# A change to a kernel

A Trainium2 kernel in raw Bass. Each change is traced through the code before it is run; then its result is given, and at the end why.

## The inputs

From the reference program:

~~~python
D_MODEL = 1024
BATCH = 1
SEQ = 512
DEPTH = 1
MEM_LEN = 256
ROPE_THETA = 10000.0
EPS = 1e-6
Q_BLOCK = 128
DSA_HEADS = 8
DSA_HEAD_DIM = 64
IDX_HEADS = 8
IDX_DIM = 64
TOPK_MAX = 256
MLA_HEADS = 8
MLA_NOPE = 64
MLA_ROPE = 32
MLA_QK = MLA_NOPE + MLA_ROPE
MLA_V = 64
MLA_Q_RANK = 256
MLA_KV_RANK = 128
MEM_HEADS = 4
MEM_HEAD_DIM = 64
N_GROUPS = 4
EXPERTS_PER_GROUP = 4
N_EXPERTS = N_GROUPS * EXPERTS_PER_GROUP
TOPK_IN_GROUP = 2
D_EXPERT = 256
DSA_WIDTH = DSA_HEADS * DSA_HEAD_DIM
MLA_WIDTH = MLA_HEADS * MLA_V
IN_SIZES = (DSA_WIDTH, DSA_HEAD_DIM, DSA_HEAD_DIM, IDX_HEADS * IDX_DIM, IDX_DIM, IDX_HEADS,
            MLA_Q_RANK, MLA_KV_RANK, MLA_ROPE, D_MODEL, D_MODEL)
IN_OFFSETS = tuple(int(v) for v in np.cumsum(IN_SIZES)[:-1])
N_IN = int(sum(IN_SIZES))
DEPTH_2 = 2
HEAD_DIM = 64
ROPE_DIM = HEAD_DIM // 4
ROPE_THETA_2 = 500000.0
FOX_HEADS = D_MODEL // (2 * HEAD_DIM)
NSA_HEADS = D_MODEL // (2 * HEAD_DIM)
NSA_KV_GROUPS = 2
CMP_BLOCK = 32
def setup_inputs(seed=0):
    out = dict(first_inputs(seed))
    for name, value in second_inputs(seed + 1).items():
        if name != "x":
            out[name + "_2"] = value
    return out
def setup_inputs(seed=0):
    import zlib
    import numpy as np
    out = dict(_drawn_inputs(seed))
    spreads = {}
    factors = {'dsa_q_norm_g': 8.0,
     'dsa_k_norm_g': 5.503,
     'mla_cq_norm_g': 7.129,
     'mla_ckv_norm_g': 7.236,
     'mla_q_norm_g': 8.0,
     'mla_k_norm_g': 7.876,
     'mem_x_norm_g': 5.473,
     'mem_q_norm_g': 7.843,
     'mem_k_norm_g': 8.0,
     'ev_cmp_pos_k_2': 200.0,
     'ev_cmp_pos_v_2': 78.064,
     'od_lambda_2': 8.0,
     'od_subln_g_2': 200.0,
     'moe_norm_g': 7.529,
     'moe_expert_bias': 8.0,
     'sandwich_g_2': 3.141,
     'mem_norm_g_2': 20.501}
    for name, (base, spread) in spreads.items():
        noise = np.random.default_rng([zlib.crc32(name.encode()), seed]).standard_normal(out[name].shape)
        drawn = base * np.exp(spread * noise) if base else spread * noise
        out[name] = __import__('jax').numpy.asarray(drawn.astype(out[name].dtype))
    for name, factor in factors.items():
        out[name] = (out[name] * factor).astype(out[name].dtype)
    return out
~~~

## The kernel

This version passes the check below. Parts that the changes do not touch are left out, as marked.

~~~python
import math
from collections import deque
from contextlib import ExitStack
import numpy as np
import concourse.bass as bass
import concourse.mybir as mybir
from concourse.alu_op_type import AluOpType as ALU
F32 = mybir.dt.float32
F32R = mybir.dt.float32r
I32 = mybir.dt.int32
ACT = mybir.ActivationFunctionType
AX = mybir.AxisListType.X
T = 512
NQ = 4
D = 1024
DC = 8
EPS = 1e-6
NEG = -1e30
LOWEST = -3e38
LAM_INIT = 0.8 - 0.6 * math.exp(-0.3)
# ... lines 21 to 27 stand in the diff
NTA = 4
NTD = 2
NBANK = 7
AMID = 2
NSA = 3
NSD = 4
A_Q, A_K, A_V, A_IQ, A_IK, A_IW, A_CQ, A_CKV, A_KPE, A_GD, A_GM = (
    0, 512, 576, 640, 1152, 1216, 1224, 1480, 1608, 1640, 2664)
(E_FQ, E_FK, E_FV, E_FL, E_NQ, E_KC, E_VC, E_KS, E_VS, E_KW, E_VW, E_GL) = (
    0, 512, 1024, 1536, 1544, 2056, 2184, 2312, 2440, 2568, 2696, 2824)
def cols(a, b):
    return tuple(range(a, b))
SPREAD = (*range(8), *range(16, 40), *range(8, 16), *range(40, 64))
def spread_cols(a, b):
    return tuple(h + k for h in range(a, b, 64) for k in SPREAD)
def chunked(v):
    return np.ascontiguousarray(v.reshape(-1, 128).T)
def column(*parts):
    out = np.zeros((128, 1), np.float32)
    at = 0
    for p in parts:
        if isinstance(p, int):
            at += p
            continue
        out[at:at + len(p), 0] = p
        at += len(p)
    return out
SMALL = [
    ("g_attn", 8, lambda a: chunked(a["attn_norm_g"][0])),
    ("g_q", 1, lambda a: column(a["dsa_q_norm_g"][0], a["dsa_q_norm_g"][0])),
    ("g_k", 1, lambda a: column(a["dsa_k_norm_g"][0], a["dsa_k_norm_g"][0])),
    ("g_cq", 2, lambda a: chunked(a["mla_cq_norm_g"][0])),
    ("g_ckv", 1, lambda a: chunked(a["mla_ckv_norm_g"][0])),
    ("g_mqn", 1, lambda a: column(*[a["mla_q_norm_g"][0][0:64]] * 2)),
    ("g_mqr", 1, lambda a: column(*[a["mla_q_norm_g"][0][64:96]] * 4)),
    ("g_mkn", 1, lambda a: column(*[a["mla_k_norm_g"][0][0:64]] * 2)),
    ("g_mk", 1, lambda a: column(a["mla_k_norm_g"][0])),
    ("g_memx", 8, lambda a: chunked(a["mem_x_norm_g"][0])),
    ("g_mem", 8, lambda a: chunked(a["mem_norm_g"][0])),
    ("g_memq", 1, lambda a: column(a["mem_q_norm_g"][0], a["mem_q_norm_g"][0])),
    ("g_memk", 1, lambda a: column(a["mem_k_norm_g"][0], a["mem_k_norm_g"][0])),
    ("g_moe", 8, lambda a: chunked(a["moe_norm_g"][0])),
    ("w_router", 160, lambda a: np.concatenate([a["moe_w_group"][0], a["moe_w_expert"][0]], axis=1)
        .reshape(8, 128, 20).transpose(1, 0, 2).reshape(128, 160)),
    ("e_bias", 16, lambda a: np.broadcast_to(a["moe_expert_bias"][0], (128, 16))),
    ("sand", 96, lambda a: np.concatenate([chunked(a["sandwich_g_2"][l, j]) for l in range(2) for j in range(6)], axis=1)),
    ("g_mem2", 16, lambda a: np.concatenate([chunked(a["mem_norm_g_2"][l]) for l in range(2)], axis=1)),
    ("f_bias", 1, lambda a: column(*[a["ev_fox_fbias_2"][0]] * 2, 48, *[a["ev_fox_fbias_2"][0]] * 2)),
    ("pos_k", 32, lambda a: np.concatenate([a["ev_cmp_pos_k_2"][0].T[SPREAD, :]] * 2, axis=0)),
    ("pos_v", 32, lambda a: np.concatenate([a["ev_cmp_pos_v_2"][0].T] * 2, axis=0)),
    ("w2_k", 64, lambda a: a["ev_cmp_w2_k_2"][0][:, SPREAD]),
    ("w2_v", 64, lambda a: a["ev_cmp_w2_v_2"][0]),
    ("lambda", 256, lambda a: np.broadcast_to(a["od_lambda_2"][0].reshape(256), (128, 256))),
    ("g_sub", 1, lambda a: chunked(a["od_subln_g_2"][0])),
]
SMALL_AT = {}
NSMALL = 0
for _name, _n, _ in SMALL:
    SMALL_AT[_name] = (NSMALL, _n)
    NSMALL += _n
def rotation(n, heads, half):
    m = np.zeros((128, 128), np.float32)
    for h0 in range(0, n, heads):
        for i in range(half):
            m[h0 + half + i, h0 + i] = -1.0
            m[h0 + i, h0 + half + i] = 1.0
    return m
def shape_constants():
    ident = np.eye(128, dtype=np.float32)
    blk = np.zeros((128, 128), np.float32)
    blk[:64, :64] = 1.0
    blk[64:, 64:] = 1.0
    blk4 = np.zeros((128, 4), np.float32)
    blk4[np.arange(128), np.arange(128) // 32] = 1.0
    tri = np.zeros((128, 512), np.float32)
    k = np.arange(128)
    tri[:, 384:] = np.where(k[None, :] <= k[:, None], 0.0, NEG)
    q = np.arange(T).reshape(NQ, 128)
    cmp_end = np.arange(NCMP) * 16 + 31
    cm = np.where(cmp_end[None, None, :] <= q.T[:, :, None], 0.0, NEG).astype(np.float32)
# ... lines 108 to 143 left out
class Plan:
# ... lines 145 to 154 left out
    def tables(self):
# ... lines 156 to 160 left out
        self.at_raw, self.raw_before = rotation_of([RAW_X if r else RAW for r in self.routed])
        halves = [m for m in range(self.n_tiles) if self.split[m]]
        slots, before = rotation_of([HALVES_X if self.routed[m] else HALVES for m in halves])
        self.half = dict(zip(halves, slots))
        self.before = {m: None if b is None else halves[b] for m, b in zip(halves, before)}
# ... lines 166 to 172 left out
    def reachable(self, n, m):
        half, raw = self.before.get(n), self.raw_before[n]
        if self.routed[n] and m < self.first_routed:
            return False
        return (half is None or half < m) and (raw is None or self.split[raw] or raw < m)
def rotation_of(sizes):
    users, slots, before = {}, [], []
# ... lines 180 to 182 left out
        before.append(users.get(i))
        users[i] = n
    return slots, before
class Side:
    def __init__(self, name, plan, e, pools=()):
        self.name, self.plan, self.e = name, plan, e
        self.count, self.seen, self.last = {}, {}, None
        self.pools = {p: deque((i, ()) for i in range(n)) for p, n in pools}
        self.next_split, self.next_block, self.steps = 0, 0, 0
        self.beside = iter(())
    def done(self, *key):
        if not key:
            self.steps += 1
            key = ("step", self.name, self.steps)
        name = f"{SAME.get(key[0], key[0])}_{self.name}"
        self.count[name] = self.count.get(name, 0) + 1
        self.plan.at[key] = (name, self.count[name])
        self.last = key
        return self.plan.sem(name), 1
    def landing(self, name, *key):
        self.count[name] = self.count.get(name, 0) + 16
        self.plan.at[key] = (name, self.count[name])
        self.last = key
        return self.plan.sem(name), 16
    def alias(self, *key):
        if self.last in self.plan.at:
            self.plan.at[key] = self.plan.at[self.last]
    def wait_ge(self, *key):
        key = key or self.last
        if key not in self.plan.at:
            assert self.plan.dry, key
            return
        name, value = self.plan.at[key]
        if value > self.seen.get(name, 0):
            self.seen[name] = value
            self.e.wait_ge(self.plan.sem(name), value)
    def take(self, pool, *key):
        i, after = self.pools[pool].popleft()
        for k in after:
            self.wait_ge(*k)
        self.plan.slot[key] = i
        return i
    def give(self, pool, key, *after):
        self.pools[pool].append((self.plan.slot[key], after))
    def give_next(self, pool, key, *after):
        self.pools[pool].appendleft((self.plan.slot[key], after))
    def set_apart(self, pool, other, n):
        self.pools[other] = deque(self.pools[pool].popleft() for _ in range(n))
    def put_back(self, pool, other):
        self.pools[pool].extend(self.pools.pop(other))
    def tick(self, n=1):
        for _ in range(n):
            next(self.beside, None)
    def flush(self):
        for _ in self.beside:
            pass
def bc(ap, n):
    return ap.unsqueeze(2).broadcast_to([ap.shape[0], ap.shape[1], n])
def by_tile(ap, n):
    return ap.rearrange("p (i m) -> p i m", i=n)
class Kernel:
    def __init__(self, nc, ctx, dram):
        self.nc, self.dram = nc, dram
        self.plan = Plan(nc, ctx)
        def sb(name, shape, dt=F32):
            return ctx.enter_context(nc.sbuf_tensor(name, shape, dt))
        self.xT = sb("xT", [128, DC, T])
        with ExitStack() as own:
            self.hh = own.enter_context(nc.sbuf_tensor("hh", [128, DC, T], F32R))
        self.S_h = sb("S_h", [128, DC, T])
        with ExitStack() as own:
            self.hl = own.enter_context(nc.sbuf_tensor("hl", [128, DC, T], F32R))
        self.S_l = sb("S_l", [128, DC, T])
        self.raw = sb("raw", [128, RAW, 1024])
        self.wh = sb("wh", [128, HALVES, 1024], F32R)
        self.wl = sb("wl", [128, HALVES, 1024], F32R)
        with ExitStack() as own:
            self.act = own.enter_context(nc.sbuf_tensor("act", [128, 32, T], F32R))
            self.Y = own.enter_context(nc.sbuf_tensor("Y", [128, DC, T], F32))
            self.wr = own.enter_context(nc.sbuf_tensor("wr", [128, 2, 160], F32R))
# ... lines 263 to 269 stand in the diff
            self.rows = ob("rows", [128, NQ * ROW])
            self.Xb = ob("Xb", [128, 2, ROW])
            self.aT = ob("aT", [128, 2, 2, 2, 128], F32R)
            self.acts = ob("acts", [128, 2, 256])
            self.below = ob("below", [128, 128])
            self.identr = ob("identr", [128, 128], F32R)
        self.area = sb("area", [128, 24, T])
        self.S = sb("Sb", [128, 2, NQ, T])
        self.PT = sb("PT", [128, NQ, T])
        self.PTf = self.PT[:, :, :].rearrange("p a b -> p (a b)")
        self.O = sb("O", [128, NQ, T])
        self.sel = sb("sel", [128, 3, T])
        self.tab = sb("tab", [128, 4, T])
        self.ta = sb("ta", [128, NTA, T])
        self.td = sb("td", [128, NTD, T])
        self.small = sb("small", [128, NSMALL])
        self.const = sb("const", [128, NCONST])
        self.R = sb("R", [128, T])
        self.rt = sb("rt", [128, NQ])
        self.et = sb("et", [128, NQ])
        self.stat = sb("stat", [128, NSA + NSD, 32])
        self.mis = sb("mis", [128, 512])
        self.banks = [ctx.enter_context(nc.psum_tensor(f"ps{i}", [128, T], F32))[:, :] for i in range(8)]
        self.ACC = self.banks[NBANK]
        self.ident, self.ones, self.blk = self.cs("ident"), self.cs("ones"), self.cs("blk")
        self.eps = self.cs("eps")
    def sm(self, name, j=0, n=1, rows=slice(0, 128)):
        a = SMALL_AT[name][0] + j
        return self.small[rows, a:a + n]
    def cs(self, name, j=0, n=None, rows=slice(0, 128)):
        a, w = CONST_AT[name]
# ... lines 301 to 306 stand in the diff
        return (self.wh[:, i, :], self.wl[:, i, :]) if i < HALVES else (self.wh_x[:, i - HALVES, :],
                                                                       self.wl_x[:, i - HALVES, :])
    def bank(self, *key):
        return self.banks[self.plan.slot.get(key, 0)]
    def tan(self, *key):
        return self.ta[:, self.plan.slot.get(key, 0), :]
    def tdn(self, *key):
        return self.td[:, self.plan.slot.get(key, 0), :]
    def st_a(self, *key):
        return self.stat[:, self.plan.slot.get(key, 0), :]
    def st_d(self, *key):
        return self.stat[:, NSA + self.plan.slot.get(key, 0), :]
    def h(self, st):
        return [(self.hh[:, k, :], self.hl[:, k, :], [("hi", st, k), ("lo", st, k)]) for k in range(DC)]
    def parts(self, hi, lo, n, *key):
        return [(self.act[:, hi + c, :], self.act[:, lo + c, :], [("hi", *key, c), ("lo", *key, c)]) for c in range(n)]
    def tri(self, i):
        return self.cs("tri", 384 - 128 * i, 128 * (i + 1))
def weights_sp(K, me):
    plan, at, group = K.plan, 0, {}
    for m in range(plan.n_tiles):
        b = plan.raw_before[m]
        if b is None:
            if plan.at_raw[m] >= RAW:
                me.wait_ge("end", "pe", ("matt", "mem0"))
        elif plan.split[b]:
            me.wait_ge("wh", b)
            me.wait_ge("wl", b)
        else:
            me.wait_ge("wused", b)
        if plan.routed[m]:
            g, n = plan.routed[m]
            if g >= 4 and g not in group and not plan.dry:
                me.wait_ge("route", "groups")
                group[g] = me.e.value_load(K.group_of[0:1, g - 4:g - 3], min_val=0, max_val=3)
            src = K.dram["d_moe"][g % 4, n, :, :]
            if g in group:
                src = K.dram["d_moe"][bass.ds(group[g], 1), n:n + 1, :, :].rearrange("a b p c -> (a b p) c")
# ... lines 345 to 351 stand in the diff
        split_to(K, me, K.plan.reach[K.plan.tile[key] if key else 0])
def split_to(K, me, last):
    plan = K.plan
    while me.next_split <= last:
        m = me.next_split
        me.next_split += 1
        if not plan.split[m]:
            continue
        raw, (hi, lo) = K.raw_tile(m), K.halves(m)
        if me.name == "act":
            me.wait_ge("raw", m)
            free_half(K, me, m)
            me.e.activation(hi, raw, ACT.Copy).then_inc(*me.done("wh", m))
        elif me.name == ("pool" if (m % 2 or m in plan.low_pool) and not plan.routed[m] else "dve"):
            me.wait_ge("raw", m)
            free_half(K, me, m)
            me.wait_ge("wh", m)
            me.e.tensor_tensor(lo, raw, hi.bitcast(F32), ALU.subtract).then_inc(*me.done("wl", m))
def free_half(K, me, m):
    if K.plan.before[m] is not None:
        me.wait_ge("wused", K.plan.before[m])
    elif K.plan.half[m] >= HALVES:
        me.wait_ge("end", "pe", ("matt", "mem0"))
def block(K, me, split, key):
    plan = K.plan
    if plan.dry:
        while plan.blocks and len(plan.blocks) % 8 and plan.blocks[-1][0] != split:
            plan.blocks.append((plan.blocks[-1][0], None))
        plan.blocks.append((split, key))
        return len(plan.blocks) - 1
    while plan.blocks[me.next_block] != (split, key):
        me.next_block += 1
    me.next_block += 1
    return me.next_block - 1
def padded(K, b):
    end = b + 1
    while end % 8 and end < len(K.plan.blocks) and K.plan.blocks[end][1] is None:
        end += 1
    return end % 8 == 0 or end == len(K.plan.blocks)
def raw_of(K, tile):
    return K.raw[:, 0, :] if K.plan.dry else K.raw_tile(tile)
def halves_of_tile(K, tile):
    return (K.wh[:, 0, :], K.wl[:, 0, :]) if K.plan.dry else K.halves(tile)
def keep_warm(K, me, key, bank):
    for _ in range(K.warm.get(key, 0)):
        me.e.matmul(bank[:, 0:128], K.ones, K.ones, start=True, stop=True)
def linear(K, me, key, name, layer, columns, src, m=128, n=T, row0=0, after=None, pool="ps", amid=None):
    bank = K.banks[me.take(pool, *key)]
    keep_warm(K, me, key, bank)
    for k, (hi, lo, ready) in enumerate(src):
        b = block(K, me, lo is not None, (name, layer, row0 + 128 * k, columns))
        tile, c = b // 8, slice(b % 8 * 128, b % 8 * 128 + m)
        last, end = k == len(src) - 1, padded(K, b) and not K.plan.dry
        for r in ready:
            me.wait_ge(*r)
        if lo is None:
            me.wait_ge("raw", tile)
            mm = me.e.matmul(bank[0:m, 0:n], raw_of(K, tile)[:, c], hi, start=k == 0, stop=last)
        else:
            me.wait_ge("wh", tile)
            me.wait_ge("wl", tile)
            wh, wl = halves_of_tile(K, tile)
            me.e.matmul(bank[0:m, 0:n], wh[:, c], hi, start=k == 0, stop=False)
            me.e.matmul(bank[0:m, 0:n], wh[:, c], lo, start=False, stop=False)
            mm = me.e.matmul(bank[0:m, 0:n], wl[:, c], hi, start=False, stop=last)
        if end:
            mm.then_inc(*me.done("wused", tile))
        if amid and k == AMID:
            norm_spread_pe(K, me, amid)
        if last:
            K.plan.tile[key] = tile
            if end:
                me.alias(*key)
            else:
                mm.then_inc(*me.done("mm", *key))
                me.alias(*key)
    if after is not None:
        me.give(pool, key, *after)
    return bank
def linear_group(K, me, specs, src, norm=None):
# ... lines 432 to 434 left out
    for k, (hi, lo, ready) in enumerate(src):
# ... lines 436 to 454 left out
        for bank, (b, end), (key, name, layer, columns, m) in zip(banks, blocks, specs):
# ... lines 456 to 460 left out
            elif last:
# ... lines 462 to 465 left out
def column_sums(K, me, acc, sq, key, first, last, rows=128, ncol=T, nh=1):
# ... lines 467 to 476 left out
def spread_root(K, me, key, s, inv, after, rows=128, ncol=T, nh=1):
# ... lines 478 to 490 left out
LAST_ADDED = {"n0": 3, "n1": 6, "n2": 6, "n3": 6, "n5": 5, "n6": 6, "n8": 5, ("y", "x4"): 6, ("y", "x7"): 6,
              ("y", ("ffn", 0)): 5, ("y", ("ffn", 1)): 5, ("y", "x5"): 5, ("y", "x8"): 5, "n4": 3, "n7": 3}
def summed_tiles(st):
# ... lines 494 to 497 left out
    return [7, 0] if st in ("n3", "n6") else [0, 7]
def tile_sum(st, k):
    return ("ss", st) if k == summed_tiles(st)[-1] else ("ssk", st, k)
def squares_act(K, me, st, k, src, *ready):
# ... lines 502 to 507 left out
    elif k:
# ... lines 509 to 520 left out
    order = summed_tiles(st)
# ... lines 522 to 534 left out
def root_act(K, me, st, acc, summed, width, ncol=T, nh=1):
# ... lines 536 to 538 left out
    me.e.activation(s, summed_columns(acc, ncol, nh), ACT.Sqrt, bias=K.eps, scale=1.0 / width).then_inc(*me.done("root", st))
    me.give("sa", ("stat", st), ("bc", st))
def root_dve(K, me, st, ncol=T, nh=1):
# ... lines 542 to 544 left out
def chunk_act(K, me, st, k, *ready):
# ... lines 546 to 548 left out
    if st != "n0":
        me.wait_ge("hfree", st)
# ... lines 551 to 621 left out
def heads_pe(K, me, st, weight, src, items, norm, group, done=False, values=None):
# ... lines 623 to 639 left out
    if own_norm:
# ... lines 641 to 644 left out
        elif not values:
# ... lines 646 to 665 left out
def heads_act(K, me, st, items, norm, group, done=False, lag=2):
# ... lines 667 to 692 left out
def scaled_var_dve(K, me, st, acc, norm, width, nh=1):
# ... lines 694 to 704 left out
def scaled_root_act(K, me, st, nh=1, late=None):
# ... lines 706 to 729 left out
def heads_dve(K, me, st, items, norm, group, done=False, lag=2, hold=0):
# ... lines 731 to 734 left out
    for step in range(n_ + 3):
# ... lines 736 to 739 left out
        if 0 <= n < n_:
# ... lines 741 to 755 left out
            elif it["norm"]:
# ... lines 757 to 771 left out
def heads_pool(K, me, st, items, lag=2):
# ... lines 773 to 780 left out
def values_turn_pe(K, me, st, items, n, ntile, pool="ps"):
# ... lines 782 to 788 left out
def values_pe(K, me, st, items, ntile=NQ, ticks=0):
# ... lines 790 to 806 left out
def values_act(K, me, st, items, ntile=NQ, ticks=0):
# ... lines 808 to 815 left out
def values_out_dve(K, me, st, items, n, ntile, norm=None):
    m = items[n]["m"]
    dst, src = items[n]["dst"], by_tile(K.bank("turn", st, n)[:, 0:m * ntile], ntile)
# ... lines 819 to 831 left out
def values_dve(K, me, st, items, ntile=NQ, ticks=0, norm=None):
# ... lines 833 to 840 left out
def values_pool(K, me, st, items, ticks=0):
# ... lines 842 to 896 left out
def turned_at(K, a, it, p, h, pk):
# ... lines 898 to 900 left out
    elif h == 0:
        at = (0, 512, 896)[pk]
    elif pk == 0:
# ... lines 904 to 972 left out
def attention_pool(K, me, a, items, ticks=0):
# ... lines 974 to 1057 left out
def attention_pe(K, me, a, items, ticks=0):
# ... lines 1059 to 1073 left out
def attention_act(K, me, a, items, first=(), pt_first=(), ticks=0, finish=None):
# ... lines 1075 to 1090 left out
def attention_dve(K, me, a, items, first=(), pt_first=(), ticks=0, values=None, finish=None):
# ... lines 1092 to 1123 left out
def whole_at(K, it):
    return (K.S_l if it["add"] else K.O)[:, it["c"], :]
# ... lines 1126 to 1136 left out
    K.o_last[c] = key
# ... lines 1138 to 1143 left out
def whole_out(K, me, st, at, ready, war):
    for c in range(4):
        if me.name == ("pool" if c % 2 else "dve"):
# ... lines 1147 to 1149 left out
            me.e.tensor_copy(K.area[:, at + c, :], K.O[:, c, :]).then_inc(*me.done("whole", st, c))
def halves_of(K, me, st, c, hi, lo, src, ready, war, eng):
# ... lines 1152 to 1156 left out
    elif me.name == eng:
# ... lines 1158 to 1166 left out
def angle_table(K, me, tb, j, pos, scratch, free, war=()):
# ... lines 1168 to 1236 left out
def head_sums(K, me, acc, sq, key, column, ones, first=False, last=False, rows=slice(0, 128)):
# ... lines 1238 to 1249 left out
def latent_pe(K, me):
    for c in range(4):
        linear(K, me, ("L", "kn", c), "mla_w_ukv", 0, K.c_kn[c], K.src_kv, 128, after=[("raw", "kn", c)])
# ... lines 1253 to 1289 left out
def square_of(K, me, key, src, summed, rows=slice(0, 128)):
# ... lines 1291 to 1293 left out
def heads_root_act(K, me, st, scale=1.0):
# ... lines 1295 to 1297 left out
def latent_act(K, me):
    me.wait_ge("tok", "idx", 0)
    square_of(K, me, ("kpe",), K.common, ("ss", "kpe"), COMMON)
    for c in range(4):
        me.wait_ge("L", "kn", c)
        square_of(K, me, ("kn", c), K.bank("L", "kn", c), ("ss", "kn", c))
        for g in range(2):
            rows = slice(64 * g, 64 * g + 64)
            me.e.activation(K.k_head[2 * c + g][0:64, :], K.bank("L", "kn", c)[rows, :], ACT.Copy,
                            scale=K.sm("g_mkn", rows=rows)).then_inc(*me.done("raw", "kn", c))
# ... lines 1308 to 1330 left out
def keys_dve(K, me, n):
    me.wait_ge("bc", "mlak", n)
    me.wait_ge("raw", "kn", n // 2)
# ... lines 1334 to 1399 left out
def mixer_tables(K):
    a, O = K.area, K.O
    K.early_gates = (2, 3, 5, 6, 8, 9, 11, 12, 14, 15)
    K.g_idx, K.g_lat, K.g_mla, K.g_ka, K.g_dsa = (2, 3), 5, (None, 6, None, 8, None, 9, None, 11), 12, (14, None, 15)
    K.gate_dve = (14, 15)
# ... lines 1405 to 1408 left out
    K.gate_home = {2: a[:, 16, :], 3: a[:, 17, :], 5: a[:, 18, :], 14: a[:, 0, :], 15: a[:, 1, :]}
    K.gate_war = {2: [], 3: [], 5: [], 14: [("end", "pe", "mla_att")], 15: [("end", "pe", "mla_att")]}
    K.i_idx = [item(cols(A_IW, A_IW + 8) + (None,) * 56 + cols(A_KPE, A_KPE + 32), a[0:96, 19, :], 96, m=96),
               item(cols(A_IK, A_IK + 64) * 2, a[:, 4, :], rope=0)]
    K.i_idx += [item(cols(A_IQ + 128 * c, A_IQ + 128 * c + 128), a[:, c, :], rope=0) for c in range(4)]
    late = K.mis[:, 160:192]
    K.i_qa = [item(cols(A_Q + 128 * c, A_Q + 128 * c + 128), a[:, 20 + c, :], norm=(2, 64, K.sm("g_q")), rope=0,
                   late=(late[:, 8 * c:8 * c + 8], 64 ** -0.5)) for c in range(4)]
# ... lines 1417 to 1421 left out
    K.late_mla, K.src_q, K.src_kv = late, src_q, src_kv
    K.q_head, K.k_head = ([a[:, n + h, :] for h in range(8)] for n in (0, 8))
    K.common = a[COMMON, 19, :]
    K.qr = [K.S[:, 0, 2 + r, :] for r in range(2)]
    K.c_kn = [cols(256 * c, 256 * c + 64) + cols(256 * c + 128, 256 * c + 192) for c in range(4)]
    K.c_qn = [cols(192 * c, 192 * c + 64) + cols(192 * c + 96, 192 * c + 160) for c in range(4)]
    K.c_qr = [sum((cols(96 * (4 * r + h) + 64, 96 * (4 * r + h) + 96) for h in ORDER), ()) for r in range(2)]
    vb = a[:, 16:20, :]
    K.i_vb = [dict(weight="mla_w_ukv", cols=cols(256 * c + 64, 256 * c + 128) + cols(256 * c + 192, 256 * c + 256),
                   src=src_kv, m=128, dst=vb[:, :, 128 * c:128 * c + 128],
                   war=[("kr", 7)] + [("spilled", m) for m in (2, 3, 5)]) for c in range(4)]
    K.i_mla_att = [causal(K.q_head[n][0:96, :], K.k_head[n][0:96, :], 96 ** -0.5, lambda j, n=n: vb[:, j, 64 * n:64 * n + 64],
                          [("qn", n // 2), ("tok", "mlar", 1 + n // 4), ("keys", n)], [("val", "vb", n // 2)], n // 2, K.tri,
                          war=[("end", "pe", "vb")], late=late[:, 8 * (n // 2):8 * (n // 2) + 8],
                          late_tok=[("late", "mlaq")]) for n in range(8)]
    war = [("end", "pe", "mla_att")]
    K.i_ka = [item(cols(A_K, A_K + 64) * 2, a[:, 4, :], norm=(2, 64, K.sm("g_k")), rope=0, war=war)]
    dv = a[:, 5, 0:256].rearrange("p (i m) -> p i m", i=NQ)
    K.i_dv = [dict(weight="w_in", cols=cols(A_V, A_V + 64), src=K.h("n0"), m=64, dst=dv, war=war)]
    def dsa_mask(i):
        return K.tri(0) if i == 0 else K.sel[:, i - 1, 0:128 * (i + 1)]
    K.i_dsa = []
    for n in range(8):
        rows = slice(64 * (n % 2), 64 * (n % 2) + 64)
        K.i_dsa.append(causal(a[rows, 20 + n // 2, :], a[rows, 4, :], 64 ** -0.5, lambda j: dv[:, j, :],
                              [("tok", "qa", n // 2), ("tok", "ka", 0)], [("val", "dv", 0)], n // 2, dsa_mask,
                              late=late_qa[:, 8 * (n // 2):8 * (n // 2) + 8], late_tok=[("late", ("qa", n // 2))],
                              mask_tok=[("mask", i) for i in range(1, NQ)], war=[("whole", "ob", c) for c in range(4)]))
# ... lines 1450 to 1478 left out
def gate_spilled_act(K, me, m):
    src = K.gate_home[m] if m in K.gate_home else K.tan("kept", m)
# ... lines 1481 to 1484 left out
    me.e.dma_start(K.dram["d_gate"][m, :, :], src).then_inc(*me.landing(f"spill{e % 3}", "spilled", m))
def gate_back(K, m):
    n, g = divmod(m, 2)
    return K.S[:, n // 4, n % 4, :] if g else K.area[:, 16 + n, :]
def gate_back_act(K, me, m):
# ... lines 1490 to 1496 left out
    me.e.dma_start(gate_back(K, m), K.dram["d_gate"][m, :, :]).then_inc(*me.landing(f"spill{e % 3}", "gate_back", m))
# ... lines 1498 to 1503 left out
def mixer_pe(K, me):
# ... lines 1505 to 1511 left out
    for i in range(NQ):
        tp = me.e.transpose(bank[:, 8 * i:8 * i + 8], K.area[0:8, 19, 128 * i:128 * i + 128], K.ident[0:8, 0:8])
    tp.then_inc(*me.done("iwt"))
    me.give("ps", ("iw",), ("iw",))
    for i in range(1, NQ):
        w = 128 * (i + 1)
        for n in range(8):
# ... lines 1519 to 1522 left out
            me.e.matmul(bank[:, 0:w], K.area[rows, n // 2, 128 * i:128 * i + 128], K.area[rows, 4, 0:w], start=True,
# ... lines 1524 to 1543 left out
    me.beside = gates_pe(K, me, K.g_mla)
# ... lines 1545 to 1547 left out
    me.beside = gates_pe(K, me, K.g_dsa)
    attention_pe(K, me, "dsa", K.i_dsa, ticks=1)
    oa, ob = K.parts(0, 4, 4, "oa"), K.parts(8, 12, 4, "ob")
    for m in range(2 * DC):
# ... lines 1552 to 1554 left out
        linear(K, me, ("branch", m), ("w_branch_dsa", "w_branch_mla")[g], 0, cols(128 * n, 128 * n + 128), (oa, ob)[g],
               after=[("gated", m)])
    me.alias("end", "pe", "gates")
    me.alias("hfree", "n1")
# ... lines 1559 to 1579 left out
def mixer_act(K, me):
    me.e.dma_start(K.const[:, 0:129], K.dram["d_const"][:, 0:129]).then_inc(*me.landing("const0", "const0"))
# ... lines 1582 to 1626 left out
    me.beside = gates_att_act(K, me, K.g_mla)
# ... lines 1628 to 1633 left out
    me.beside = gates_att_act(K, me, K.g_dsa)
# ... lines 1635 to 1637 left out
    parts_of(K, me, "ob", 4, 8, lambda c: K.area[:, 16 + c, :], [("whole", "ob", c) for c in range(4)],
             [("end", "pe", "dsa")])
    me.beside = angle_table(K, me, 4, 2, None, later_scratch(K), (), [("end", "pe", "dsa")])
# ... lines 1641 to 1663 left out
def mixer_dve(K, me):
# ... lines 1665 to 1694 left out
    me.beside = select_dve(K, me)
# ... lines 1696 to 1713 left out
    whole_out(K, me, "ob", 16, [("out", "mla_att", c) for c in range(4)], [("end", "pe", "mla_att")])
# ... lines 1715 to 1718 left out
    me.beside = gates_att_dve(K, me, K.g_dsa)
# ... lines 1720 to 1722 left out
    parts_of(K, me, "ob", 4, 8, lambda c: K.area[:, 16 + c, :], [("whole", "ob", c) for c in range(4)],
             [("end", "pe", "dsa")])
    free = [("end", "pe", "dsa")] + [(h, "oa", c) for h in ("hi", "lo") for c in (1, 2)]
    me.beside = angle_table(K, me, 4, 2, K.O[:, 0, :].bitcast(I32), later_scratch(K), free)
# ... lines 1727 to 1754 left out
def mixer_pool(K, me):
# ... lines 1756 to 1766 left out
    me.e.dma_start(K.dram["d_ys"][last:last + 128, :], zeros[:, 0:D]).then_inc(*me.landing("zeros", "zeros", "last"))
    for b in range(NBLK):
        me.e.dma_start(K.dram["d_xs"][128 * b:128 * b + 128, :], zeros).then_inc(*me.landing("zeros", "zeros", b))
# ... lines 1770 to 1775 left out
    me.beside = gates_ahead(K, me, K.g_mla)
    attention_pool(K, me, "mla_att", K.i_mla_att, ticks=1)
    whole_out(K, me, "ob", 16, [("out", "mla_att", c) for c in range(4)], [("end", "pe", "mla_att")])
# ... lines 1779 to 1781 left out
    me.beside = gates_ahead(K, me, K.g_dsa)
# ... lines 1783 to 1785 left out
    parts_of(K, me, "ob", 4, 8, lambda c: K.area[:, 16 + c, :], [("whole", "ob", c) for c in range(4)],
# ... lines 1787 to 1789 left out
    me.e.dma_start(K.O[:, 0, :].bitcast(I32), K.dram["d_pos"][:, 1, :]).then_inc(*me.landing("pos2", "pos", 4))
# ... lines 1791 to 1809 left out
def residual_pe(K, me, v, name, layer, src, norm=None, side=None):
# ... lines 1811 to 1823 left out
def residual_act(K, me, v, norm, side=None):
# ... lines 1825 to 1838 left out
def residual_dve(K, me, v, before, norm, side=None):
# ... lines 1840 to 1858 left out
def residual_pool(K, me, v, norm, side=None):
# ... lines 1860 to 1870 left out
def sandwich_pe(K, me, v, name, layer, src, side=None):
# ... lines 1872 to 1881 left out
def sandwich_act(K, me, v, norm, side=None):
# ... lines 1883 to 1892 left out
def sandwich_dve(K, me, v, gain_j, before, norm, war=(), side=None):
# ... lines 1894 to 1905 left out
def sandwich_pool(K, me, v, before, norm, side=None):
# ... lines 1907 to 1982 left out
def mem_tables(K):
# ... lines 1984 to 1994 left out
    def mT(s):
        base = K.mem[s]["base"]
        return K.area[:, base:base + 4, :].rearrange("p a (b t) -> p (a b) t", b=2)
# ... lines 1998 to 2011 left out
def mem_load(K, me, s):
    for k in K.mem[s]["war"]:
        me.wait_ge(*k)
    me.e.dma_start(K.mT(s), K.dram[K.mem[s]["dram"]][:, :, :]).then_inc(*me.landing("memory", "memory", s))
# ... lines 2016 to 2102 left out
def memory_tables(K, s, norm):
    m, at = K.mem[s], K.mem[s]["at"]
    late = [K.mis[:, 192 + 8 * c:200 + 8 * c] for c in range(2)]
    q = [item(cols(128 * c, 128 * c + 128), K.area[:, at + c, :]) for c in range(2)]
# ... lines 2107 to 2111 left out
    for n in range(4):
        rows = slice(64 * (n % 2), 64 * (n % 2) + 64)
        def mats(i, n=n, rows=rows):
            return [(K.area[rows, at + n // 2, 128 * i:128 * i + 128], K.kT[rows, n // 2, :])]
# ... lines 2116 to 2123 left out
def memory_pe(K, me, s, norm, after):
# ... lines 2125 to 2127 left out
    me.alias("hfree", after)
# ... lines 2129 to 2380 left out
def moe_pe(K, me):
# ... lines 2382 to 2388 left out
    me.alias("hfree", "n3")
# ... lines 2390 to 2498 left out
def moe_act(K, me):
# ... lines 2500 to 2507 left out
    def load_block(b):
# ... lines 2509 to 2512 left out
        me.e.dma_start(K.Xb[:, b % 2, :], K.dram["d_xs"][128 * b:128 * b + 128, :]).then_inc(
            *me.landing(f"block{b % 2}", "block", b))
# ... lines 2515 to 2521 left out
    def store(b):
# ... lines 2523 to 2526 left out
        me.e.dma_start(K.dram["d_ys"][128 * b:128 * b + 128, :], K.y_rows[b % 2]).then_inc(
            *me.landing(f"stored{b % 2}", "stored", b))
# ... lines 2529 to 2562 left out
    for k in range(DC):
        chunk_act(K, me, "n3", k, ("x", "x3", k))
# ... lines 2565 to 2583 left out
def moe_dve(K, me):
# ... lines 2585 to 2633 left out
    for k in range(DC + 1):
# ... lines 2635 to 2638 left out
        if k:
            chunk_dve(K, me, "n3", k - 1)
def moe_pool(K, me):
# ... lines 2642 to 2644 left out
    for i in range(NQ):
        for half in range(2):
            me.wait_ge("row", i, half)
        me.e.indirect_dma_start(K.dram["d_xs"][:, :], bass.IndirectOffsetOnAxis(ap=K.dest[:, i:i + 1], axis=0), K.row[i],
                                None).then_inc(*me.landing("sorted", "sorted", i))
# ... lines 2650 to 2652 left out
    for i in range(NQ):
        me.e.indirect_dma_start(K.y_rows[i], None, K.dram["d_ys"][:, :],
                                bass.IndirectOffsetOnAxis(ap=K.dest[:, i:i + 1], axis=0)).then_inc(
            *me.landing(f"returned{i}", "returned", i))
    ahead(K, me, ("moe", NBLK - 1, 22))
    group_ahead(K, me, "x3", 0)
    for k in range(DC):
        squares_pool(K, me, "n3", k)
# ... lines 2661 to 2735 left out
def ffn_pe(K, me, l, norm):
    parts, st = ffn_units(l), ("ffn", l)
    for n in range(4):
        if n < 3:
            gated_pe(K, me, st, n, parts[n], K.h(norm), norm)
        if n == 2:
            me.alias("hfree", K.next_norm[st])
# ... lines 2743 to 2801 left out
def even_tables(K):
    a = K.area
# ... lines 2804 to 2810 left out
    K.i_fv = [dict(weight="ev_w_in_2", cols=cols(E_FV + 128 * c, E_FV + 128 * c + 128), src=K.h("n3"), m=128,
# ... lines 2812 to 2831 left out
    K.i_vsw = [dict(weight="ev_w_in_2", cols=cols(o, o + 128), src=K.h("n3"), m=128, dst=d, war=war)
# ... lines 2833 to 2843 left out
def forget_gates(K, me):
    if me.name == "dve":
        me.wait_ge("tok", "fqk", 0)
        me.wait_ge("end", "pe", "moe")
        me.e.tensor_scalar(K.z, K.area[:, 12, :], K.sm("f_bias"), None, ALU.add).then_inc(*me.done("forget", "fz"))
# ... lines 2849 to 2867 left out
    if me.name == "act":
        me.wait_ge("forget", "cr")
        me.e.activation(K.az[32:56, :], K.area[32:56, 12, :], ACT.Sigmoid).then_inc(*me.done("forget", "bgate"))
# ... lines 2871 to 2881 left out
def block_half(K, s, half):
    a0 = 10 + 4 * s + 2 * half
    return K.area[:, a0:a0 + 2, :].rearrange("p a b -> p (a b)")[:, 0:2 * NCMP * 16]
def compressed_side(K, me):
    e, a = me.e, K.area
# ... lines 2887 to 2900 left out
    for s in range(2):
        hs = a[0:2 * NCMP, 18, 256 * s:256 * s + 128]
        u = a[0:2 * NCMP, 18, 256 * s + 128:256 * s + 256]
        for l0 in range(0, 32, 8):
            if me.name == "pe":
# ... lines 2906 to 2908 left out
                for l in range(l0, l0 + 8):
                    b = block(K, me, False, ("cmp_w1", s, l, None))
                    tile, end = b // 8, padded(K, b) and not K.plan.dry
                    me.wait_ge("raw", tile)
# ... lines 2913 to 2917 left out
                    elif l == 31:
# ... lines 2919 to 2924 left out
            elif me.name != "sp":
# ... lines 2926 to 3071 left out
def even_pe(K, me):
    h = K.h("n3")
    heads_pe(K, me, "fqk", "ev_w_in_2", h, K.i_fqk, "n3", 3)
# ... lines 3075 to 3078 left out
    heads_pe(K, me, "nsa", "ev_w_in_2", h, K.i_nsa, "n3", 0)
# ... lines 3080 to 3082 left out
    me.alias("hfree", "n4")
# ... lines 3084 to 3086 left out
def even_act(K, me):
    heads_act(K, me, "fqk", K.i_fqk, "n3", 3)
# ... lines 3089 to 3093 left out
    heads_act(K, me, "nsa", K.i_nsa, "n3", 0)
# ... lines 3095 to 3102 left out
def even_forget_out(K, me):
    last = len(pairs_of(K.i_branch)) - 1
    parts_of(K, me, "of", 4, 0, lambda c: K.area[:, 20 + c, :], [("whole", "of", c) for c in range(4)],
# ... lines 3106 to 3109 left out
def even_dve(K, me):
    heads_dve(K, me, "fqk", K.i_fqk, "n3", 3)
    me.beside = forget_gates(K, me)
    values_dve(K, me, "fv", K.i_fv, ticks=1, norm="n3")
# ... lines 3114 to 3117 left out
    heads_dve(K, me, "nsa", K.i_nsa, "n3", 0)
    values_dve(K, me, "vsw", K.i_vsw, norm="n3")
# ... lines 3120 to 3128 left out
def even_pool(K, me):
    heads_pool(K, me, "fqk", K.i_fqk)
    values_pool(K, me, "fv", K.i_fv)
    for p in range(4):
# ... lines 3133 to 3138 left out
        me.e.tensor_scalar(K.area[:, 15 + p % 2, :], K.CR, K.cs("pick", p, 1), None, ALU.mult).then_inc(
# ... lines 3140 to 3160 left out
def diff_tables(K):
    a = K.area
# ... lines 3163 to 3284 left out
def diff_pe(K, me):
# ... lines 3286 to 3306 left out
    me.alias("hfree", "n7")
# ... lines 3308 to 3436 left out
def tables(K):
    oa = [(h, "oa", c) for h in ("hi", "lo") for c in range(4)]
    K.mg_war = [("end", "pe", "dsa")] + [(h, "ob", c) for h in ("hi", "lo") for c in range(4)]
# ... lines 3440 to 3455 left out
    order = ["n0", "n1", "n2", "n3", ("y", "x4"), "n4", ("y", "x5"), "n5", ("y", ("ffn", 0)), "n6", ("y", "x7"), "n7",
             ("y", "x8"), "n8", ("y", ("ffn", 1))]
    gains = dict(n0=("g_attn", 0), n1=("g_memx", 0), n2=("g_moe", 0), n3=("sand", 0), n4=("sand", 16), n5=("sand", 32),
# ... lines 3459 to 3463 left out
    K.second = {"mla_att": None, "dsa": [K.area[:, 6 + n, :] for n in range(8)], "nsa": [K.S_h[:, n, :] for n in range(8)],
                "fox": [K.area[:, 17 + n, :] for n in range(7)] + [K.sel[:, 2, :]]}
# ... lines 3466 to 3530 left out
def sp_program(K, me):
    d = K.dram
    weights = weights_sp(K, me)
    me.e.dma_start(K.small[:, :], d["d_small"][:, :]).then_inc(*me.landing("small", "small"))
    for k in range(DC):
        me.e.dma_start(K.xT[:, k, :], d["d_x"][:, k, :]).then_inc(*me.landing(f"x{k}", "x", 0, k))
        if k in FIRST_AT:
            next(weights, None)
    me.e.dma_start(K.const[:, 129:NCONST], d["d_const"][:, 129:NCONST]).then_inc(*me.landing("const", "const"))
    me.e.dma_start(K.O[:, 0, :].bitcast(I32), d["d_pos"][:, 0, :]).then_inc(*me.landing("pos", "pos", 0))
# ... lines 3541 to 3543 left out
    for n in range(DC):
        me.wait_ge("x", ("ffn", 1), n)
        me.e.dma_start(d["d_out"][:, n, :], K.xT[:, n, :]).then_inc(*me.landing("out", "stored", n))
# ... lines 3547 to 3636 left out
~~~

## The check

Each version is built for the chip and then run in the instruction-level simulator with its race detector on. The run must end, and the outputs must be finite and agree with the reference within bounds. A version can fail by a data race, a semaphore race, a deadlock, NaN or inf, wrong values, a read of memory that it has not written, or a refusal by the build. The simulator fills memory that was never written with NaN and refuses most reads of bytes that still belong to an earlier tile.

## Change 1, to the kernel above

~~~diff
--- before.py
+++ after.py
@@ -21,7 +21,8 @@
 NCMP = 31
 RAW = 4
 HALVES = 3
-RAW_X = 8
+RAW_O = 8
+RAW_X = 16
 HALVES_X = 5
 NBLK = 7
 ROW = D + 4
@@ -263,7 +264,7 @@
         with ExitStack() as own:
             def ob(name, shape, dt=F32):
                 return own.enter_context(nc.sbuf_tensor(name, shape, dt))
-            self.raw_x = ob("raw_x", [128, RAW_X - RAW, 1024])
+            self.raw_x = ob("raw_x", [128, RAW_O - RAW, 1024])
             self.wh_x = ob("wh_x", [128, HALVES_X - HALVES, 1024], F32R)
             self.wl_x = ob("wl_x", [128, HALVES_X - HALVES, 1024], F32R)
             self.XT = ob("XT", [128, 2, 2, DC, 128], F32R)
@@ -301,6 +302,8 @@
         return self.const[rows, a + j:a + j + (w - j if n is None else n)]
     def raw_tile(self, m):
         i = self.plan.at_raw[m]
+        if i >= RAW_O:
+            return self.area[:, 2 * (i - RAW_O):2 * (i - RAW_O) + 2, :].rearrange("p a b -> p (a b)")
         return self.raw[:, i, :] if i < RAW else self.raw_x[:, i - RAW, :]
     def halves(self, m):
         i = self.plan.half.get(m, 0)
@@ -345,7 +348,8 @@
         else:
             src = K.dram["d_w"][at, :, :]
             at += 1
-        me.e.dma_start(K.raw_tile(m), src).then_inc(*me.landing(f"raw{plan.at_raw[m]}", "raw", m))
+        i = plan.at_raw[m]
+        me.e.dma_start(K.raw_tile(m), src).then_inc(*me.landing(f"raw{i}" if i < RAW_O else f"x{i - RAW_O}", "raw", m))
         yield
 def ahead(K, me, key=None):
     if key in K.plan.tile or key is None:
~~~

### Trace

1. Hunks in order.
 - Constants: `RAW_O = 8` is new and `RAW_X` goes from 8 to 16.
 - Allocation: `raw_x` is sized `RAW_O - RAW` = 4 tiles, as before.
 - `raw_tile`: slots 8 to 15 become views of `K.area`, two rows each.
 - `weights_sp`: the load semaphore is `raw0`..`raw7` for slots below 8 and `x0`..`x7` for slots 8 to 15.

2. Shapes. Slot 8 gives `area[:, 0:2, :]` and slot 15 gives `area[:, 14:16, :]`. `area` is [128, 24, 512], so the rows used are 0 to 15 of 24. Each view merges to [128, 1024] fp32, adjacent in the free dimension. The partition stays in dim 0, as the Trainium skill's SBUF page requires of the compute engines. The routed source, `"a b p c -> (a b p) c"`, fills a tile of the same width. No index leaves the tensor.

3. Space. `raw_x` stays at 4 x 1024 x 4 = 16384 bytes per partition, and nothing else is allocated. The other uses of `RAW` keep slots 0 to 3 in `raw` and 4 to 7 in `raw_x`, so no printed index runs past `raw_x`.

4. Who gets the new slots? `RAW_X if r else RAW` gives 16 only to routed tiles, the expert weights. Other tiles rotate over 4. The picking lines of `rotation_of` are left out; its printed end records `before` per slot.

5. First trip on an area slot, say 8: `b is None` and `plan.at_raw[m] >= RAW`, so SP waits for `("end", "pe", ("matt", "mem0"))`. Could mixer or memory data still be live in rows 0 to 15? The DSA operands, `a[:, 20 + c, :]`, row 4 and row 5, end with `end pe dsa`. The gates return to rows 16 to 23 and to `S`, and the merged branches precede memory 0. The memory queries at `K.area[:, at + c, :]` are read by the PE's score matmuls, which that wait covers. Attention output is collected in `K.O` or `K.S_l`, outside the area. The scratch of `later_scratch(K)` and the memory base are on left-out lines, so an exact row map there cannot be made; nothing printed shows a later reader.

6. Second trip on the slot. For a split predecessor SP waits `("wh", b)` and `("wl", b)`, the ACT copy and the subtract that read the raw bytes; otherwise it waits `("wused", b)`. These waits look up by tile, not by memory, and so hold for the area views too.

7. Last trip: does the second model write rows 0 to 15 while expert weights are still there? `heads_pe(K, me, "fqk", "ev_w_in_2", h, ...)` uses `h = K.h("n3")`, and n3 chunks wait `("x", "x3", k)`. x3 needs the rows that `returned{i}` gathers from `d_ys`, where all blocks' results but the last one's are stored. The PE took `wh` and `wl` of every split expert tile before x3. `forget_gates` also waits `("end", "pe", "moe")`. The writes that follow n3 in data come after the raw reads. A memory 1 load is governed by `K.mem[s]["war"]`, left out; the even mixer itself occupies the area, which makes an early load there implausible.

8. Semaphore names. `sp_program` loads x with `me.landing(f"x{k}", "x", 0, k)`, also under `x0`..`x7`. Is this a collision? `landing` uses the name as its count key, on the same SP `Side`, so counts go on: x is 16, the first area tile 32, the next 48. Could value 32 be met by the wrong increments? The DMA page warns against two DMAs in flight on one semaphore. Here the x load was consumed through n0 long before memory 0 ended, and SP waits for that end before issuing the first area tile. The next load on the name waits for `wh`/`wl` of tile b, whose engines waited for its full count. There is one load in flight per name.

9. Could a late `wait_ge("x", 0, k)` for 16 overlap the increment to 32? The residual chain reads xT before memory 0's attention, so waits for the first x are behind it, and `seen` drops repeats.

10. Deadlock: SP's tile order is unchanged and `("route", "groups")` is still waited on first for chosen groups. More slots only move `raw_before` farther back. `reachable` uses that same table, so the split schedule follows. Nothing new waits on a later tile.

11. Weighing. The riskiest access is the first load into area rows 0 to 15; `me.wait_ge("end", "pe", ("matt", "mem0"))` closes it, with n3's dependence on x3 closing the far end. The shared `x` names are ordered by the same waits. The remaining doubt is the unprinted area users during the expert phase. The forecast is a pass.

Verdict before the run: it passes the check (chance of passing: 70 in 100).

### Result

The version failed with a data race.

~~~text
RaceCondition: Single-core race (core 0)
WRITE(area) without proper synchronization with prior op WRITE(raw_x) that updates s_raw4 to 16, but this WRITE only waited on s_raw4 >= 0. Both are SDMA packets (numbered per (queue, engine) ring, over the whole run, in the order their producers registered them): prior is packets on HWDGE queue of SP (qSPDynamicHW) engines 0,1,2,3,4,5,6,7,8,9,10,11,12,13,14,15 (#69 on engine 0); current is packets on HWDGE queue of SP (qSPDynamicHW) engines 0,1,2,3,4,5,6,7,8,9,10,11,12,13,14,15 (#73 on engine 0): same ring (engine 0), but no packet from #69 up to (not including) #73 carries DMB or WB, and a b [cut]
Prior Instruction I-22189 :  SP DMACopy wait:S[s_rb_pe]>=10 out=[dt.float32@raw_x_set:[[4096, 128], [1, 1024]]] in=[dt.float32@d_moe_set:[[1024, 128], [1, 1024]]] queue=qSPDynamicHW mode=Copy oob_is_err=True cce_op=AluOpType.bypass single_packet=False ant_dge_precooked=True  update:S[s_raw4]+=16
Current Instruction I-22193 :  SP DMACopy out=[dt.float32@area_set:[[12288, 128], [1, 1024]]] in=[dt.float32@d_moe_set+786432:[[1024, 128], [1, 1024]]] queue=qSPDynamicHW mode=Copy oob_is_err=True cce_op=AluOpType.bypass single_packet=False ant_dge_precooked=True  update:S[s_x0]+=16
~~~

## Trying a fix

The message sets the area write of slot 8 (`s_x0`) against the earlier `raw_x` write of slot 4 (`s_raw4`); its tail is cut. `raw_x` belongs to an `ExitStack` that closes before `area` is allocated, so their bytes coincide. In 2 KiB rows, `raw_x` covers area rows 0-7, `wh_x` 8-11, `wl_x` 12-15 and `XT` 16-23. The changed `raw_tile` therefore puts all eight new slots on live expert buffers. Waiting for tile 4 would still destroy them. Eight other 4 KiB homes are needed: `S_h` and `S_l` supply four each, once the PE has finished with `hh` and `hl`, which `("hfree", "n3")` marks. `reachable` must not offer such a slot while the first routed tile is current, as splits may precede that release.

~~~diff
--- before.py
+++ after.py
@@ -174,5 +174,5 @@
     def reachable(self, n, m):
         half, raw = self.before.get(n), self.raw_before[n]
-        if self.routed[n] and m < self.first_routed:
+        if self.routed[n] and m < self.first_routed + (self.at_raw[n] >= RAW_O):
             return False
         return (half is None or half < m) and (raw is None or self.split[raw] or raw < m)
@@ -304,5 +304,7 @@
         i = self.plan.at_raw[m]
         if i >= RAW_O:
-            return self.area[:, 2 * (i - RAW_O):2 * (i - RAW_O) + 2, :].rearrange("p a b -> p (a b)")
+            j = i - RAW_O
+            home, r = (self.S_h if j < 4 else self.S_l), 2 * (j % 4)
+            return home[:, r:r + 2, :].rearrange("p a b -> p (a b)")
         return self.raw[:, i, :] if i < RAW else self.raw_x[:, i - RAW, :]
     def halves(self, m):
@@ -331,5 +333,7 @@
         b = plan.raw_before[m]
         if b is None:
-            if plan.at_raw[m] >= RAW:
+            if plan.at_raw[m] >= RAW_O:
+                me.wait_ge("hfree", "n3")
+            elif plan.at_raw[m] >= RAW:
                 me.wait_ge("end", "pe", ("matt", "mem0"))
         elif plan.split[b]:
~~~

The eight slots no longer share bytes with `raw_x`, `wh_x`, `wl_x` or `XT`, and their first loads follow the PE's last use of the old h. The n3 chunks overwrite them only after x3, which depends on the expert matmuls. No space is added. Two risks rest on left-out lines: another use of `S_h` or `S_l` among the experts, perhaps `y_rows`, and a split placed before the release, which would deadlock. A pass is slightly likelier than not. Chance of passing: 57 in 100.

The patched version passed the check.

The run confirms the move to `S_h` and `S_l` with the release wait; it was not on a chip. The patch cures the fault and keeps 16 slots, giving up loads into the new eight before `("hfree", "n3")`. "`reachable` must not offer such a slot" is a guess at left-out lines: that hunk is not proven needed, and may add more order than needed.

## Why change 1 failed

The deciding rule, that tensors of a closed scope share bytes with those allocated after it, comes from the code. Before the change each routed slot had bytes of its own within the rotation, so the `raw_before` waits on the split or the use of the previous tile guarded every reload.

A chip would be harmed: the Trainium skill's DMA page says two DMAs through one engine are not ordered. Even in order, slot 8's load may replace slot 4's tile before it has been read.

The trace in hindsight. No step visited the allocation scopes. Step 3 counted `raw_x` at 16384 bytes and stopped at "nothing else is allocated", without asking where `area` begins. Step 5 looked for mixer and memory data in rows 0 to 15, but never for the expert phase's own buffers, although the constructor shows them under `with ExitStack() as own:`, with `self.area = sb(...)` at the outer indent.

Step 6 treated the `raw_before` waits as sufficient "by tile, not by memory". They protect one slot number, not two slots over the same bytes.

Step 5's "nothing printed shows a later reader" is therefore false: `split_to` reads the `raw_x` tiles through `K.raw_tile(m)`. Step 11 says that the mem0 wait closes the first load; that wait orders slot 8 after mem0 but not after slot 4.

The shared `x` names of steps 8 and 9 were no fault: the patched version keeps that naming.

To carry over. When a buffer slot is moved onto an existing tensor, list every tensor that can share its bytes, which with `nc.sbuf_tensor` scopes, as here, means those of scopes closed before it and, if its own scope has closed, those allocated later, and compare byte ranges, including the other slots of the same rotation. A wait keyed by slot number does not cover a second slot on the same bytes.
